# A change to a kernel

A Trainium2 kernel in raw Bass. Each change is traced through the code before it is run; then its result is given, and at the end why.

## The inputs

From the reference program:

~~~python
D_MODEL = 1024
BATCH = 1
SEQ = 512
DEPTH = 2
N_SUB = 3
HALF_STEP = 0.5
D_FF = 2816
CONV_WIDTH = 4
EPS = 1e-6
LRU_WIDTH = D_MODEL
LRU_HEADS = 8
LRU_BLOCK = LRU_WIDTH // LRU_HEADS
LRU_C = 8.0
SSD_WIDTH = D_MODEL
SSD_HEADDIM = 64
SSD_HEADS = SSD_WIDTH // SSD_HEADDIM
SSD_GROUPS = 2
SSD_STATE = 128
SSD_CHUNK = 128
SSD_CONV_DIM = SSD_WIDTH + 2 * SSD_GROUPS * SSD_STATE
HYB_SPLITS = (LRU_WIDTH, 2 * LRU_WIDTH, 2 * LRU_WIDTH + SSD_WIDTH, 2 * LRU_WIDTH + SSD_WIDTH + SSD_CONV_DIM)
HYB_IN = HYB_SPLITS[-1] + SSD_HEADS
HYB_OUT = LRU_WIDTH + SSD_WIDTH
MLSTM_WIDTH = 2 * D_MODEL
MLSTM_HEADS = 4
MLSTM_HEADDIM = MLSTM_WIDTH // MLSTM_HEADS
MLSTM_QKV_BLOCK = 4
MLSTM_CHUNK = 64
N_EVEN = (DEPTH + 1) // 2
N_ODD = DEPTH // 2
DEPTH_2 = 1
HEAD_DIM = 64
ATTN_GROUPS = ((128, 1), (512, 4), (2048, 16))
ATTN_HEADS_PER_GROUP = 4
ATTN_HEADS = ATTN_HEADS_PER_GROUP * len(ATTN_GROUPS)
ATTN_WIDTH = ATTN_HEADS * HEAD_DIM
ATTN_BLOCK = 128
ROPE_THETA = 500000.0
def setup_inputs(seed=0):
    out = dict(first_inputs(seed))
    for name, value in second_inputs(seed + 1).items():
        if name != "x":
            out[name + "_2"] = value
    return out
def setup_inputs(seed=0):
    import zlib
    import numpy as np
    out = dict(_drawn_inputs(seed))
    spreads = {}
    factors = {'lru_ba': 8.0,
     'lru_bx': 8.0,
     'ssd_conv_b': 2.992,
     'ssd_d': 3.202,
     'mlstm_conv_b': 3.139,
     'mlstm_norm_g': 2.741,
     'mlstm_skip': 4.074,
     'norm_mix_post_2': 3.839,
     'norm_ffn_pre_2': 3.513,
     'norm_ffn_post_2': 4.148,
     'iclr_a0_2': 5.989,
     'gn_w_2': 4.386,
     'gn_b_2': 8.0}
    for name, (base, spread) in spreads.items():
        noise = np.random.default_rng([zlib.crc32(name.encode()), seed]).standard_normal(out[name].shape)
        drawn = base * np.exp(spread * noise) if base else spread * noise
        out[name] = __import__('jax').numpy.asarray(drawn.astype(out[name].dtype))
    for name, factor in factors.items():
        out[name] = (out[name] * factor).astype(out[name].dtype)
    return out
~~~

## The kernel

This version passes the check below. Parts that the changes do not touch are left out, as marked.

~~~python
from contextlib import ExitStack, contextmanager, nullcontext
import numpy as np
import concourse.bass as bass
from concourse import mybir
F32 = mybir.dt.float32
F32R = mybir.dt.float32r
I32 = mybir.dt.int32
ALU = mybir.AluOpType
ACT = mybir.ActivationFunctionType
AX_X = mybir.AxisListType.X
P = 128
S = 512
NT = S // P
D = 1024
# ... lines 15 to 32 left out
XBC = DC + 2 * SSD_G
# ... lines 34 to 209 left out
def gemm(K, w, kb, n_tiles, nxt, mm, pe_wait, act_evac=None, dve_evac=None, turn=4, post=None, side=None, head=None, squares=None, fetched=RING, fetch=RING, aside=None, slots_free=None, dve_first=None, unroll=False, pe_more=None, pool_work=None, sp_more=None, dve_lead=None, ready_k=None, begun=0, ahead=0):
# ... lines 211 to 942 left out
def norm(K, name, src, gain, gate, squares=None, store=None):
# ... lines 944 to 946 left out
    with one_block(K) as block:
# ... lines 948 to 968 left out
        def _(dve):
            v = nc.vector
            v.tensor_tensor(K.gain[:], gain, gate, ALU.mult).then_inc(K.x_written.sem, 1)
# ... lines 972 to 983 left out
def swiglu(K, name, w_gu, w_down, nxt, head, gate, ada=None, double=False, follow=None):
# ... lines 985 to 1023 left out
    project(K, w_down, KB_MAX, 2, mm2, nxt, gate, 0.5, Squares(K, name, K.arena + 2 * FC * S * 4, gain="final_g" if double else None, vacated=vacated),
# ... lines 1025 to 1028 left out
def project(K, w, kb, tpo, mm, nxt, gate, half, squares, turn=4, side=None, ready=None, follow=None):
# ... lines 1030 to 1056 left out
    def coefficients(dve):
        dve.wait_ge(free.sem, free(0))
        dve.wait_ge(K.ada_out.sem, K.ada_out(0))
        nc.vector.tensor_scalar(K.coef[:], gate, 1.0, half, ALU.add, ALU.mult).then_inc(K.coef_done.sem, 1)
# ... lines 1061 to 1095 left out
def stream_out(K, w, n, nxt, act_evac, dve_evac=None, post=None, head=None, squares=None, fetched=RING, fetch=RING, aside=None, slots_free=None, ready=None, bank0=0, unroll=False, pe_more=None, pool_work=None, sp_more=None, ready_k=None, begun=0, ahead=0):
# ... lines 1097 to 1103 left out
    gemm(K, w, DC, n, nxt, mm, pe_wait, act_evac, dve_evac, post=post, head=head, squares=squares,
         fetched=fetched, fetch=fetch, aside=aside, slots_free=slots_free, unroll=unroll, pe_more=pe_more, pool_work=pool_work, sp_more=sp_more, ready_k=ready_k, begun=begun, ahead=ahead)
# ... lines 1106 to 1135 left out
LENT = [("bc", "rot", DC), ("eb", "turned", 2 * DC), ("arg", "sine", 2 * NT * DC), ("ex", "qk", DC), ("mask", "vt_mm", DC), ("xt", "vt", DC),
        ("xdt", "s_mm", 2 * DC), ("st_mm", "masked", DC), ("state", "max", (2 * NT - 3) * DC), ("y_mm", "nb", DC), ("yt", "p", DC),
        ("y", "l", DC), ("cd", "pt_mm", DC), ("th", "pt", DC), ("sq", "pv", DC), ("sq_added", "o", DC + 1), ("hi_l", "ml_mm", DC),
        ("lo_l", "rows", DC), ("n_sum", "e", 1), ("n_root", "bc", 1), ("n_rs", "fin", 1), ("n_row", "hi", 1), ("scaled", "zeroed", DC), ("hi_s", "trig", DC)]
def hybrid(K, nxt, head, gate):
# ... lines 1141 to 1169 left out
    GA, MA = A + GATE * CH, B + DC * CH
# ... lines 1171 to 1173 left out
    state = K.at("ssd_state", [P, NT - 1, P], F32, MA)
# ... lines 1175 to 1407 left out
    def back_pe(pe, p):
# ... lines 1409 to 1421 left out
        for hd, rows in halves:
            for c in range(1, NT):
                last = pe_mm(K.ps[Y][rows, c * P:(c + 1) * P], state[:, c - 1, rows], part(eb[:, hd, :], c), start=False, stop=True, skip_group_check=True)
# ... lines 1425 to 1437 left out
    def state_dve(dve, p):
        dve.wait_ge(st_mm, p + 1)
        v.tensor_copy(state[:, 0, :], K.ps[ST][:, 0:P]).then_inc(state_done, 1)
        for c in range(1, NT - 1):
            dve.wait_ge(state_done, STATES * p + 1 + 2 * (c - 1))
            for hd in range(2):
                cols = slice(hd * SSD_P, (hd + 1) * SSD_P)
                v.scalar_tensor_tensor(state[:, c, cols], state[:, c - 1, cols], edec[:, c, 2 * p + hd:2 * p + hd + 1],
# ... lines 1446 to 1574 left out
    def coefficients(dve):
        dve.wait_ge(free.sem, free(0))
        dve.wait_ge(K.ada_out.sem, K.ada_out(0))
        v.tensor_scalar(K.coef[:], gate, 1.0, None, ALU.add).then_inc(K.coef_done.sem, 1)
# ... lines 1579 to 1587 left out
def mlstm(K, nxt, head, gate, follow=None):
# ... lines 1589 to 1655 left out
    project(K, d["w_mdown"], DC, 2, mm, nxt, gate, 1.0, Squares(K, "ml", A, vacated=(lo_done, MLC)), follow=follow,
# ... lines 1657 to 1699 left out
def ml_heads(K, M):
    nc, mm = K.nc, K.nc.tensor.matmul
    names = ("gate_mm", "gate_rows", "gate_tok", "softplus", "abs", "exp", "lf_tr", "i_tr", "i_row", "lf_row", "F", "m", "r", "c_row", "col_tr", "em", "ccol",
             "y_mm", "y", "v_mm", "v", "vc", "rb_mm", "arg", "ex", "causal", "s_mm", "s", "den_mm", "den", "num_mm", "sq", "sq_sum", "ss_mm", "var", "root",
# ... lines 1704 to 1725 left out
    def after(eng, name, n):
        eng.wait_ge(N[name].sem, N[name](n))
# ... lines 1728 to 1740 left out
    with one_block(K) as block:
        @block.tensor
        def _(pe):
# ... lines 1744 to 1787 left out
            def scores(h, parts):
                after(pe, "v", 4 * h + 4)
                for sb in parts:
                    for c in range(HC):
                        last = mm(score_bank(sb), y[:, c, tok(sb)], xc[HC * h + c][:, sb * P:], start=c == 0, stop=c == HC - 1)
                    sig(last, "s_mm")
# ... lines 1794 to 1945 left out
        def _(dve):
# ... lines 1947 to 1988 left out
            def weighted(h, parts):
                for sb in parts:
                    after(dve, "causal", 4 * h + sb + 1)
                    after(dve, "s_mm", 4 * h + (sb + 1 if sb < 2 else 4))
# ... lines 1993 to 2018 left out
            def normed(h, parts):
                after(dve, "spr", h + 1)
                for c in parts:
                    sig(w.scalar_tensor_tensor(squares_of(h)[:, c, :], K.ps[c][:], K.cols[:, gcol + HC * h + c:gcol + HC * h + c + 1], spr[:], ALU.mult, ALU.mult), "nrm")
# ... lines 2023 to 2033 left out
            for h in range(1, ML_H):
# ... lines 2035 to 2040 left out
                normed(h - 1, (0, 1, 2))
                weighted(h, (2, 3))
                normed(h - 1, (3,))
# ... lines 2044 to 2049 left out
            normed(ML_H - 1, range(HC))
# ... lines 2051 to 2056 left out
def second_block(K, head):
# ... lines 2058 to 2121 left out
    with one_block(K) as block:
        @block.tensor
        def _(pe):
            pe.wait_ge(at.n["fin"].sem, at.n["fin"](1))
            early.tile(pe, 0)
        @block.sync
        def _(sp):
            sp.wait_ge(at.n["fin"].sem, at.n["fin"](2))
# ... lines 2130 to 2202 left out
    norm(K, "n2p", mix, col(K, "mix_post", 0, 8), gate=gt1, squares=Squares(K, "x2", K.h_at + 4 * S * 4))
# ... lines 2204 to 2253 left out
    norm(K, "n2f", f, col(K, "ffn_post", 0, 8), gate=gt2, store=K.stored)
# ... lines 2255 to 2273 left out
class Attention:
# ... lines 2275 to 2367 left out
    def pe(self, pe, t):
# ... lines 2369 to 2396 left out
        if u is not None:
            pe.wait_ge(n["qk"].sem, n["qk"](2 * u + 2))
            for hd in range(2):
# ... lines 2400 to 2402 left out
                last.then_inc(n["s_mm"].sem, 1)
# ... lines 2404 to 2451 left out
    def dve(self, dve, t):
# ... lines 2453 to 2469 left out
        if u is not None:
            g, c, wide = u // 2, u % 2, self.wide(u)
            own = self.masks[:, 1 if g == 2 else 0, :]
            for hd in range(2):
# ... lines 2474 to 2476 left out
                dve.wait_ge(n["s_mm"].sem, n["s_mm"](2 * u + hd + 1))
# ... lines 2478 to 2518 left out
    def sum_dve(self, dve, c):
# ... lines 2520 to 2526 left out
        v.tensor_tensor(o[0], o[0], o[2], ALU.add).then_inc(n["fin"].sem, 1)
    def split_act(self, act):
        for c in range(2):
            act.wait_ge(self.n["fin"].sem, self.n["fin"](c + 1))
# ... lines 2531 to 2585 left out
RWKV_FETCH = 2
RWKV_DECAY = -float(np.exp(-0.5))
def low_rank(K):
    raw = K.w_raw_at + RWKV_FETCH * SLOT_BYTES
    return [K.at(f"rw_{n}", [P, P], F32, raw + 5 * S * 4 + m * P * 4) for m, n in enumerate(("w_lora", "w_gate"))]
def rwkv(K, lora, rkv, base, w_low, first_loaded, early):
    nc, d = K.nc, K.dram
    at = [base]
    def sb(name, shape):
        t = K.at("rw_" + name, shape, F32, at[0])
        at[0] += (int(np.prod(shape[1:])) * 4 + 31) // 32 * 32
        return t
    raw = K.w_raw_at + RWKV_FETCH * SLOT_BYTES
    spare = [raw + n * S * 4 for n in range(5)] + [a + SLOT_BYTES + n * S * 4 for a in (K.w_hi_at, K.w_lo_at) for n in range(2)]
    def away(name, shape):
        return K.at("rw_" + name, shape, F32, spare.pop(0))
    L, NC = CHUNK, S // CHUNK
    masks = sb("masks", [P, 9 * L + 2 * P])
    log_w, a, kkn = (sb(n, [P, S]) for n in ("logw", "a", "kk"))
    kc, bc, ac, rc = ([sb(name, [P, S]), away(name + "1", [P, S])] for name in ("k", "b", "a_dec", "r"))
    w_lora, w_gate = w_low
    solve, bt = sb("a_tok_akT", [P, 2, 2, NT, L]), sb("b_tok", [P, NT, P])
    vt, kt = ([sb(f"{n}{x}", [P, NT, P]) for x in range(2)] for n in ("v_tok", "k_tok"))
    abT_T, rbk = sb("abT_T", [P, 2, NT, 2, L]), sb("rbkT", [P, 2, 2, NT, L])
    at_, akT = solve[:, 0], solve[:, 1]
    g = away("g", [P, S])
    TT = away("TT", [P, NT, 2, L])
    W = away("W", [P, 2, NT, L])
    off0, off1 = (away(n, [P, NT, 2, L]) for n in ("off0", "off1"))
    abT, T, rbT, rkT = abT_T[:, 0], abT_T[:, 1], rbk[:, :, 0], rbk[:, :, 1]
    off, akv = (off0, off1), akT
    xu = (kkn.rearrange("p (n t k) -> p n t k", n=2, t=NT), akT)
    q, G, Hs, sh = sb("q", [P, S]), sb("G", [P, NC, HD]), sb("H", [P, NC, HD]), sb("sh", [P, NC, HD])
    ysq = sb("ysq", [P, S])
    mid, pm, ka1 = sb("mid", [P, NC]), sb("pm", [P, NC]), sb("ka1", [P, DC])
    rn, rs = sb("rn", [P, NC]), sb("rs", [P, NC])
    pp = [sb(f"pp{x}", [P, NC]) for x in range(2)]
    assert at[0] <= K.arena_end, at[0] - K.arena_end
    strict, pair, causal, eye = (masks[:, n * L:(n + 1) * L] for n in range(4))
    strict_pair = masks[:, 0:2 * L].rearrange("p (n k) -> p n k", n=2)
    level = [masks[:, (4 + n) * L:(5 + n) * L] for n in range(LEVELS)]
    scan = K.at("rw_scan", [P, S // 2], F32, K.w_hi_at + SLOT_BYTES + 2 * S * 4)
    same, centre = masks[:, 9 * L:9 * L + P], masks[:, 9 * L + P:9 * L + 2 * P]
# ... lines 2629 to 2635 stand in the diff
    STEPS = NC - 2
    PER = {"lora": 2, "sig": 2, "kk": 1, "sq": 1, "ss": 1, "ssm": 1, "root": 1, "rn": 1, "rn_mm": 1, "kkn": 1, "akk": 1, "cs": 2, "mid": 1, "cen": 1, "exc": 1,
           "k2a": 1, "k2b": 1, "rk": 1, "rk_mm": 1, "bonus": 1, "exp": 4, "pp": 1, "rdec": 1, "adec": 1, "kdec": 1, "bdec": 1,
           "tr": 3, "tok": 3, "bt_mm": 1, "bt": 1, "score": 3, "mask": 6, "eye": 1, "off": LEVELS, "w_mm": LEVELS, "w": LEVELS,
           "dT": LEVELS - 1, "dTT": 1, "T": 2 * (LEVELS - 1), "turned": LEVELS, "TT": LEVELS + 1, "akv_mm": 1, "akv": 1, "xu_mm": 1, "xu0": 1, "xu1": 1,
           "qy_mm": 1, "gh_mm": 1, "q": 2, "h": 2, "g": 2, "s_mm": STEPS, "s": STEPS, "y_mm": 1, "y": 2, "ctr": 1, "yc": 1, "ysq": 1,
           "var": 1, "varm": 1, "deviation": 1, "rs": 1, "rs_mm": 1, "gate_mm": 1, "gate": 1, "yn": 2, "out": 1}
    N = {n: K.count("rw_" + n) for n in PER}
    def sig(ins, name):
        ins.then_inc(N[name].sem, 1)
    def after(eng, i, name, n):
        eng.wait_ge(N[name].sem, PER[name] * i + n)
    loaded, ka_done = K.sem("rw_loaded"), K.sem("rw_ka")
    w_loaded = [K.sem(f"rw_w_loaded{x}") for x in range(2)]
    def flat(x):
        return x.rearrange("p h t k -> p (h t k)")
    def tiles(x):
        return x.rearrange("p t k -> p (t k)")
    def by(x, n):
        return x.rearrange("p (t k) -> p t k", t=n)
    def all_blocks(mask):
        return mask[:, None, None, :].to_broadcast([P, 2, NT, L])
    def of_head(bank):
        return bank.rearrange("p (n t k) -> p n t k", n=2, t=NT)
    def natural(x, u):
        return x.rearrange("p (t u k) -> p t u k", t=NT, u=2)[:, :, u, :]
    def half(x, lv, second):
        return x.rearrange("p e (n h b) -> p e n h b", h=2, b=2 << lv)[:, :, :, second, :]
    def of_tiles(bank):
        return bank.rearrange("p (t u k) -> p t u k", t=NT, u=2)
    def second(x, lv):
        return x.rearrange("p t u (n h b) -> p (t u n) h b", h=2, b=2 << lv)[:, :, 1, :]
    def by_head(x):
        return x.rearrange("p h t k -> p h (t k)")
    def chunk(n, i):
        return rkv[:, n * DC + i, :]
    def cols(c):
        return slice(c * L, (c + 1) * L)
    ORDER = ((0, 0), (1, 1), (1, 0), (0, 1))
    with nc.Block() as block:
        @block.sync
        def _(sp):
            sp.dma_start(masks[:], d["rwkv_masks"]).then_inc(loaded, 16)
# ... lines 2679 to 2701 left out
        def _(pool):
            gp = nc.gpsimd
            def key_rate(i, x):
                after(pool, i, "k2a", 1)
                sig(gp.tensor_tensor(kc[x][:], kc[x][:], chunk(1, i), ALU.mult), "k2b")
            def unit_rate(i, x):
                after(pool, i, "kkn", 1)
                after(pool, i, "k2a", 1)
                sig(gp.tensor_tensor(a[:], a[:], kkn[:], ALU.mult), "akk")
            def decayed(i, x):
                after(pool, i, "exp", 4)
                after(pool, i, "rk", 1)
                sig(gp.tensor_tensor(kc[x][:], kc[x][:], bc[x][:], ALU.mult), "kdec")
                after(pool, i, "pp", 1)
                sig(gp.tensor_tensor(rc[x][:], rc[x][:], chunk(0, i), ALU.mult), "rdec")
            def turn(i):
                for lv in range(LEVELS):
                    after(pool, i, "mask", 2)
                    if lv >= 2:
                        after(pool, i, "w_mm", lv - 1)
                    sig(gp.tensor_tensor(off[lv % 2][:], abT, level[lv][:, None, None, :].to_broadcast([P, NT, 2, L]), ALU.mult), "off")
                if i + 1 < DC:
                    key_rate(i + 1, (i + 1) % 2)
                    unit_rate(i + 1, (i + 1) % 2)
                    decayed(i + 1, (i + 1) % 2)
            key_rate(0, 0)
            unit_rate(0, 0)
            decayed(0, 0)
            pool.wait_ge(loaded, 16)
            early.multiplied(pool, 1)
            for i in range(DC):
                turn(i)
        @block.tensor
        def _(pe):
            mm = nc.tensor.matmul
            def lora_products(i):
                if i:
                    after(pe, i - 1, "mask", 1)
                pe.wait_ge(w_loaded[0], 16 * i) if i else pe.wait_ge(*first_loaded)
                sig(mm(FA[:], w_lora[0:HD, :], lora[0:HD, 0, :], start=True, stop=True), "lora")
                if i > 1:
                    after(pe, i - 2, "bt", 1)
                elif i:
                    after(pe, 0, "mask", 2)
                sig(mm(FB[:], w_lora[HD:P, :], lora[HD:P, 0, :], start=True, stop=True), "lora")
# ... lines 2747 to 2753 stand in the diff
            def spread(bank, r):
                for t in range(NT):
                    for hd, hr in enumerate(heads):
                        one = r[:, 2 * t + hd:2 * t + hd + 1].to_broadcast([P, HD])
                        last = mm(bank[hr, t * P:(t + 1) * P], one, K.ident, start=True, stop=True)
                return last
            def key_norms(i):
                after(pe, i, "rn", 1)
                sig(spread(FA, rn), "rn_mm")
            def bonus_sum(i, x):
                after(pe, i, "rk", 1)
                if i:
                    after(pe, i - 1, "mask", 6)
                sig(mm(FB[:], same, ysq[:], start=True, stop=True), "rk_mm")
            def tokens(bank, src, name):
                for t in range(NT):
                    last = nc.tensor.transpose(bank[:, t * P:(t + 1) * P], src[:, t * P:(t + 1) * P], K.ident)
                sig(last, name)
            def values_keys(i, x):
                after(pe, i, "bonus", 1)
                after(pe, i, "kkn", 1)
                tokens(FA, chunk(2, i), "tr")
                after(pe, i, "kdec", 1)
                tokens(FB, kc[x], "tr")
            def rate_tokens(i, x):
                if i:
                    after(pe, i - 1, "xu0", 1)
                    after(pe, i - 1, "xu1", 1)
                for t in range(NT):
                    for u, hd in ORDER:
                        hr = heads[hd]
                        last = mm(Db[u][hr, cols(t)], ac[x][hr, cols(2 * t + u)], K.ident[hr, hr], start=True, stop=True)
                sig(last, "tr")
            def step_tokens(i, x):
                if i + 1 < DC:
                    after(pe, i + 1, "mask", 2)
                tokens(FB, bc[x], "bt_mm")
            def scores(n, a_, b_):
                for t in range(NT):
                    for u, hd in ORDER:
                        hr, c = heads[hd], cols(2 * t + u)
                        last = mm(F[hd][chunk_rows[u], cols(n * NT + t)], a_[hr, c], b_[hr, c], start=True, stop=True)
# ... lines 2796 to 2830 left out
                after(pe, i, "w", lv + 1)
                after(pe, i, "TT", lv + 1)
                if lv < LEVELS - 1:
                    for t in range(NT):
                        for u, hd in ORDER:
                            hr = heads[hd]
                            last = mm(Db[hd][chunk_rows[u], cols(t)], TT[hr, t, u, :], W[hr, u, t, :], start=True, stop=True)
                    sig(last, "dT")
                else:
                    for t in range(NT):
                        for u, hd in ORDER:
                            hr = heads[hd]
                            last = mm(XT[lv][hr, cols(2 * t + u)], W[hr, u, t, :], TT[hr, t, u, :], start=True, stop=True)
                    sig(last, "dTT")
            def state(i, c):
                if c == 1:
                    after(pe, i, "q", 2)
                    after(pe, i, "h", 2)
                    after(pe, i, "g", 2)
                else:
                    after(pe, i, "s", c - 1)
                s = Hs[:, 0, :] if c == 1 else sh[:, c, :]
                if c < NC - 1:
                    for hr in heads:
                        last = mm(SB[hr, cols(c)], G[hr, c, :], s[hr, :], start=True, stop=True)
                    sig(last, "s_mm")
                for hr in heads:
                    last = mm(QY[c % 2][hr, cols(NT + c // 2)], s[hr, :], q[hr, cols(c)], start=False, stop=True, skip_group_check=True)
                if c == NC - 1:
                    sig(last, "y_mm")
            def centred(i):
                after(pe, i, "y", 2)
                after(pe, i, "s", STEPS)
                sig(mm(SB[:], centre, chunk(2, i), start=True, stop=True), "ctr")
            def variance(i):
                after(pe, i, "ysq", 1)
                for t in range(NT):
                    last = mm(VB[:, 2 * t:2 * t + 2], ysq[:, t * P:(t + 1) * P], head_cols, start=True, stop=True)
                sig(last, "var")
            def gate(i):
                after(pe, i, "yc", 1)
                pe.wait_ge(w_loaded[1], 16 * i) if i else pe.wait_ge(*first_loaded)
# ... lines 2873 to 2888 stand in the diff
                for t in range(NT):
                    for u, hd in ORDER:
                        ur = chunk_rows[u]
                        last = mm(F[u][heads[hd], cols(t)], akT[ur, hd, t, :], vt[x][ur, t, heads[hd]], start=True, stop=True)
                sig(last, "akv_mm")
            def solved(i):
                after(pe, i, "akv", 1)
                after(pe, i, "TT", LEVELS + 1)
                for t in range(NT):
                    for u, hd in ORDER:
                        hr = heads[hd]
                        last = mm(of_head(Db[hd][chunk_rows[u], :])[:, :, t, :], TT[hr, t, u, :], solve[hr, :, u, t, :], start=True, stop=True)
                sig(last, "xu_mm")
            def pieces(t, u, hd):
                ur, hr = chunk_rows[u], heads[hd]
                return ur, hr, xu[hd][ur, 0, t, :], xu[hd][ur, 1, t, :]
            def read_products(i, x):
                after(pe, i, "xu0", 1)
                after(pe, i, "xu1", 1)
                after(pe, i, "mask", 6)
                if i == 0:
                    pe.wait_ge(early.out, 4)
                for t in range(NT):
                    for u, hd in ORDER:
                        ur, hr, x_, u_ = pieces(t, u, hd)
                        mm(QY[u][hr, cols(t)], x_, rbT[ur, hd, t, :], start=t == 0, stop=True, skip_group_check=True)
                for t in range(NT):
                    for u, hd in ORDER:
                        ur, hr, x_, u_ = pieces(t, u, hd)
                        mm(QY[u][hr, cols(NT + t)], u_, rbT[ur, hd, t, :], start=False, stop=False, skip_group_check=True)
                for t in range(NT):
                    for u, hd in ORDER:
                        ur, hr, x_, u_ = pieces(t, u, hd)
                        last = mm(QY[u][hr, cols(NT + t)], vt[x][ur, t, hr], rkT[ur, hd, t, :], start=False, stop=True, skip_group_check=True)
                sig(last, "qy_mm")
            def state_products(i, x):
                if i + 1 < DC:
# ... lines 2926 to 2931 stand in the diff
                        ur, hr, x_, u_ = pieces(t, u, hd)
                        mm(GH[u][hr, cols(NT + t)], bt[ur, t, hr], u_, start=t == 0, stop=False, skip_group_check=True)
                for t in range(NT):
                    for u, hd in ORDER:
                        ur, hr, x_, u_ = pieces(t, u, hd)
                        last = mm(GH[u][hr, cols(NT + t)], kt[x][ur, t, hr], vt[x][ur, t, hr], start=False, stop=True, skip_group_check=True)
                for t in range(NT):
                    for u, hd in ORDER:
                        ur, hr, x_, u_ = pieces(t, u, hd)
                        last = mm(GH[u][hr, cols(t)], x_, bt[ur, t, hr], start=False, stop=True, skip_group_check=True)
                sig(last, "gh_mm")
            def start(i):
                lower(i, 0)
                turned(i, 0)
# ... lines 2946 to 2951 stand in the diff
                    lower(i, lv)
                    if lv == 1 and fin:
# ... lines 2954 to 2962 stand in the diff
                    if lv == 1:
                        key_scores(i, x, nxt)
# ... lines 2965 to 2983 stand in the diff
                    state(i - 1, NC - 1)
                solved(i)
                if nxt:
                    first_scores(i + 1, 1 - x)
                if fin:
                    centred(i - 1)
                if nxt:
                    rate_tokens(i + 1, 1 - x)
                if fin:
                    variance(i - 1)
                read_products(i, x)
                if nxt:
                    start(i + 1)
# ... lines 2997 to 3004 stand in the diff
            pe.wait_ge(loaded, 16)
            key_squares(0, 0)
            early.chunks(pe, 1, 3, 3)
            after(pe, 0, "sig", 1)
            key_norms(0)
            early.chunks(pe, 1, 6, 1)
            bonus_sum(0, 0)
            early.chunks(pe, 1, 7, 1)
            after(pe, 0, "sig", 2)
            values_keys(0, 0)
            first_scores(0, 0)
            rate_tokens(0, 0)
            start(0)
            for i in range(DC):
                turn(i)
            for c in range(1, NC):
                state(DC - 1, c)
                if c < NC - 1:
                    early.chunks(pe, 2, c - 1, 1)
            early.chunks(pe, 2, 6, 2)
            centred(DC - 1)
            early.chunks(pe, 3, 0, 2)
            variance(DC - 1)
            gate(DC - 1)
            early.chunks(pe, 3, 2, 2)
            deviations(DC - 1)
            early.chunks(pe, 3, 4, 4)
        @block.scalar
        def _(act):
            A = nc.scalar.activation
            w0, a0 = K.cols_at["w0"][0], K.cols_at["a0"][0]
            def keys(i, x):
                if i:
                    after(act, i - 1, "akk", 1)
                    after(act, i - 1, "adec", 1)
                if i > 1:
                    after(act, i - 2, "gh_mm", 1)
                k_k = col(K, "k_k", i)
                sig(A(ac[x][:], chunk(1, i), ACT.Square, scale=k_k), "sq")
                sig(A(kkn[:], chunk(1, i), ACT.Copy, scale=k_k), "kk")
            def rates(i):
                after(act, i, "lora", 1)
# ... lines 3047 to 3067 left out
            def centred(i):
                after(act, i, "ctr", 1)
                sig(A(ysq[:], SB[:], ACT.Square), "ysq")
            def kept(i):
                sig(A(chunk(2, i), SB[:], ACT.Copy), "yc")
            def gate(i):
# ... lines 3074 to 3076 left out
                sig(A(g[:], SB[:], ACT.Copy), "gate")
            def deviations(i):
                after(act, i, "varm", 1)
                sig(A(rs[:], rs[:], ACT.Sqrt), "deviation")
# ... lines 3081 to 3092 left out
            def grown(i, lv):
                after(act, i, "w_mm", lv + 1)
                sig(A(by_head(W[:]), both_D[:, :, 0:NT * L], ACT.Copy), "w")
                after(act, i, "turned", lv + 1)
                if lv:
                    sig(A(second(TT, lv - 1), second(of_tiles(XT[lv]), lv - 1), ACT.Copy), "TT")
                else:
                    sig(A(flat(TT[:]), XT[0][:], ACT.Copy), "TT")
            def turn(i):
                x, fin, nxt = i % 2, i > 0, i + 1 < DC
                if nxt:
                    rates(i + 1)
                for lv in range(1, LEVELS):
                    grown(i, lv)
                    if lv == 1 and fin and nxt:
# ... lines 3108 to 3118 left out
                if fin:
# ... lines 3120 to 3125 left out
                if fin:
                    centred(i - 1)
                if nxt:
                    rate_tokens(i + 1, 1 - x)
                if fin:
                    kept(i - 1)
                    deviations(i - 1)
                if nxt:
                    grown(i + 1, 0)
                step_tokens(i)
                if fin:
                    gate(i - 1)
            keys(0, 0)
            early.hi(act, 2)
            rates(0)
            early.keep(act, 0)
            norms(0)
            decays(0, 0)
            early.keep(act, 1)
            tokens(0, 0)
            rate_tokens(0, 0)
            keys(1, 1)
            grown(0, 0)
            for i in range(DC):
                turn(i)
            after(act, DC - 1, "gh_mm", 1)
            early.hi(act, 3)
            outputs(DC - 1)
            centred(DC - 1)
            kept(DC - 1)
            gate(DC - 1)
            deviations(DC - 1)
            early.hi(act, 4)
        @block.vector
        def _(dve):
            v = nc.vector
            def colv(n, i):
                return col(K, n, i)
            def decay_sum(i, x):
                after(dve, i, "sig", 1)
                for h in range(2):
                    part = slice(h * S // 2, (h + 1) * S // 2)
                    sig(v.tensor_tensor_scan(bc[x][:, part], scan[:], log_w[:, part], 0.0, ALU.mult, ALU.add), "cs")
                after(dve, i, "cs", 2)
                sig(v.tensor_copy(mid[:], by(bc[x][:], NC)[:, :, L // 2 - 1]), "mid")
# ... lines 3171 to 3177 stand in the diff
                sig(v.reciprocal(rn[:], rn[:]), "rn")
            def key_rate(i, x):
                after(dve, i, "sig", 2)
                sig(v.tensor_scalar(kc[x][:], a[:], colv("k_a", i), ka1[:, i:i + 1], ALU.mult, ALU.add), "k2a")
            def centre_sums(i, x):
                after(dve, i, "mid", 1)
                sig(v.tensor_tensor(by(bc[x][:], NC), by(bc[x][:], NC), mid[:, :, None].to_broadcast([P, NC, L]), ALU.subtract), "cen")
                after(dve, i, "cen", 1)
                after(dve, i, "ss", 1)
                sig(v.tensor_tensor(ac[x][:], bc[x][:], log_w[:], ALU.subtract), "exc")
            def bonus_terms(i, x):
                after(dve, i, "k2b", 1)
                sig(v.scalar_tensor_tensor(ysq[:], chunk(0, i), colv("r_k", i), kc[x][:], ALU.mult, ALU.mult), "rk")
            def unit_keys(i):
                after(dve, i, "rn_mm", 1)
                after(dve, i, "kk", 1)
                sig(v.tensor_tensor(kkn[:], kkn[:], FA[:], ALU.mult), "kkn")
            def bonus(i):
                after(dve, i, "rk_mm", 1)
                sig(v.tensor_tensor(chunk(1, i), FB[:], chunk(2, i), ALU.mult), "bonus")
            def step_scales(i, x):
                after(dve, i, "exp", 2)
                if i > 1:
                    after(dve, i - 2, "s", STEPS)
                sig(v.tensor_tensor(pp[x][:, 0:NC - 1], by(rc[x][:], NC)[:, 0:NC - 1, L - 1], pm[:, 1:NC], ALU.mult), "pp")
            def decayed_rate(i, x):
                after(dve, i, "exp", 4)
                after(dve, i, "kkn", 1)
                sig(v.scalar_tensor_tensor(ac[x][:], kkn[:], -1.0, ac[x][:], ALU.mult, ALU.mult), "adec")
            def decayed_step(i, x):
                after(dve, i, "akk", 1)
                after(dve, i, "kdec", 1)
                sig(v.tensor_tensor(bc[x][:], bc[x][:], a[:], ALU.mult), "bdec")
            def first_scores(i):
                after(dve, i, "score", 1)
                for hd in range(2):
                    sig(v.tensor_tensor(abT_T[:, :, :, hd, :], of_head(F[hd][:]), strict_pair[:, :, None, :].to_broadcast([P, 2, NT, L]), ALU.mult), "mask")
                after(dve, i, "mask", 2)
                sig(v.tensor_tensor(T, T, eye[:, None, None, :].to_broadcast([P, NT, 2, L]), ALU.add), "eye")
            def key_scores(i):
                after(dve, i, "score", 2)
                for hd in range(2):
                    sig(v.tensor_tensor(akT[:, hd], by(F[hd][:, 0:NT * L], NT), strict[:, None, :].to_broadcast([P, NT, L]), ALU.mult), "mask")
            def read_scores(i):
                after(dve, i, "score", 3)
                for hd in range(2):
                    sig(v.tensor_tensor(rbk[:, hd], of_head(F[hd][:]), all_blocks(causal), ALU.mult), "mask")
            def state(i, x, c):
                after(dve, i, "s_mm", c)
                sig(v.scalar_tensor_tensor(sh[:, c + 1, :], SB[:, cols(c)], pp[x][:, c:c + 1], Hs[:, c, :], ALU.mult, ALU.add), "s")
            def variance(i):
                after(dve, i, "var", 1)
                sig(v.tensor_scalar(rs[:], VB[:, 0:NC], 1.0 / HD, GN_EPS, ALU.mult, ALU.add), "varm")
            def scales(i):
                after(dve, i, "deviation", 1)
                sig(v.reciprocal(rs[:], rs[:]), "rs")
            def normed(i):
                after(dve, i, "rs_mm", 1)
                after(dve, i, "yc", 1)
                sig(v.scalar_tensor_tensor(chunk(2, i), chunk(2, i), colv("gn_w", i), RSTD[:], ALU.mult, ALU.mult), "yn")
            def gated(i):
                after(dve, i, "yn", 1)
                sig(v.scalar_tensor_tensor(chunk(2, i), chunk(2, i), colv("gn_b", i), chunk(1, i), ALU.add, ALU.add), "yn")
                after(dve, i, "yn", 2)
                after(dve, i, "gate", 1)
                sig(v.tensor_tensor(chunk(0, i), chunk(2, i), g[:], ALU.mult), "out")
            def reads(i, x):
                after(dve, i, "qy_mm", 1)
                for u in range(2):
                    sig(v.tensor_tensor(natural(q[:], u), natural(rc[x][:], u), by(QY[u][:, 0:NT * L], NT), ALU.add), "q")
            def state_terms(i, x):
                after(dve, i, "gh_mm", 1)
                for u in range(2):
                    n = NT - u
                    scale = pp[x].rearrange("p (t u) -> p t u", u=2)[:, 0:n, u:u + 1].to_broadcast([P, n, HD])
                    sig(v.tensor_tensor(natural(tiles(Hs[:]), u)[:, 0:n], by(GH[u][:, NT * L:], NT)[:, 0:n], scale, ALU.mult), "h")
            def state_maps(i, x):
                after(dve, i, "gh_mm", 1)
                for u in range(2):
                    sig(v.tensor_tensor(natural(tiles(G[:]), u), by(GH[u][:, 0:NT * L], NT), eye[:, None, :].to_broadcast([P, NT, HD]), ALU.add), "g")
            def grown(i, lv):
                after(dve, i, "dT", lv + 1)
                for hd in range(2):
                    z = half(T[:, :, hd, :], lv, 0)
                    sig(v.tensor_tensor(z, z, half(by(Db[hd][:, 0:NT * L], NT), lv, 0), ALU.add), "T")
            def inverse(i):
                after(dve, i, "dTT", 1)
                z = second(TT, LEVELS - 1)
                sig(v.tensor_tensor(z, z, second(of_tiles(XT[LEVELS - 1]), LEVELS - 1), ALU.add), "TT")
            def turn(i):
# ... lines 3268 to 3288 stand in the diff
                    centre_sums(i + 1, 1 - x)
                if fin:
                    state(i - 1, 1 - x, 3)
                read_scores(i)
                grown(i, 3)
                if fin:
                    state(i - 1, 1 - x, 4)
                if nxt:
                    key_scale(i + 1)
                    bonus_terms(i + 1, 1 - x)
# ... lines 3299 to 3309 stand in the diff
                after(dve, i, "xu_mm", 1)
                sig(v.tensor_copy(xu[1].rearrange("p n t k -> p (n t k)"), Db[1][:]), "xu1")
                if nxt:
                    first_scores(i + 1)
                if fin:
                    variance(i - 1)
# ... lines 3316 to 3321 stand in the diff
            key_sum(0)
            key_rate(0, 0)
            key_scale(0)
            centre_sums(0, 0)
            unit_keys(0)
            bonus_terms(0, 0)
            step_scales(0, 0)
            bonus(0)
            decayed_rate(0, 0)
            decayed_step(0, 0)
            dve.wait_ge(loaded, 16)
            early.multiplied(dve, 1)
            first_scores(0)
            for i in range(DC):
                turn(i)
            state_terms(DC - 1, (DC - 1) % 2)
            state_maps(DC - 1, (DC - 1) % 2)
            gated(DC - 2)
            for c in range(1, NC - 1):
                state(DC - 1, (DC - 1) % 2, c)
            early.lo(dve, 3)
            variance(DC - 1)
            scales(DC - 1)
            early.lo(dve, 4)
            normed(DC - 1)
            gated(DC - 1)
def mod(K, layer, sub, which):
    a = layer * 72 + sub * 24 + which * 8
    return K.mods[:, a:a + 8]
def terms(K, layer, sub):
    return col(K, "norm_g", layer * 24 + sub * 8, 8), mod(K, layer, sub, 1), mod(K, layer, sub, 0)
def build(nc, dram, plan=None):
    with ExitStack() as ctx:
        K = setup(nc, ctx, dram)
        K.prod_done = K.count("prod_done")
        K.conv_step = K.count("conv_step")
        d = dram
        heads = {"f00": (d.get("gu00"), DC), "hyb": (d["w_hyb"][0:DC] if "w_hyb" in d else None, DC), "f01": (d.get("gu01"), DC),
                 "f10": (d.get("gu10"), DC), "ml": (d.get("w_xm"), DC), "f11": (d.get("gu11"), DC), "b2": (d.get("w_attn"), DC)}
        plan = plan or ["f00", "hyb", "f01", "f10", "ml", "f11", "final", "b2"]
        K.stored = K.sem("out_stored")
        open_block(K)
        places = {"f00": (0, 0), "hyb": (0, 1), "f01": (0, 2), "f10": (1, 0), "ml": (1, 1), "f11": (1, 2)}
        follow = None
        for n, step in enumerate(plan):
# ... lines 3367 to 3379 left out
            gate = mod(K, layer, sub, 2)
            if step == "hyb":
                with stage(K):
                    hybrid(K, nxt, head, gate)
            elif step == "ml":
                with stage(K):
                    mlstm(K, nxt, head, gate, follow)
            else:
# ... lines 3388 to 3390 left out
                swiglu(K, step, d[f"gu{layer}{s}"], d[f"dn{layer}{s}"], nxt, head, gate, ada, double=step == "f11", follow=follow)
# ... lines 3392 to 3398 left out
def layout(I):
# ... lines 3400 to 3428 left out
    gate, x_lru, z, xbc = w_in[:, :D], w_in[:, D:2 * D], w_in[:, 2 * D:3 * D], w_in[:, 3 * D:3 * D + XBC * P]
    out["w_hyb"] = tiles_of(np.concatenate([x_lru, xbc, gate, z], axis=1), DC)
# ... lines 3431 to 3500 left out
~~~

## The check

Each version is built for the chip and then run in the instruction-level simulator with its race detector on. The run must end, and the outputs must be finite and agree with the reference within bounds. A version can fail by a data race, a semaphore race, a deadlock, NaN or inf, wrong values, a read of memory that it has not written, or a refusal by the build. The simulator fills memory that was never written with NaN and refuses most reads of bytes that still belong to an earlier tile. The race detector takes semaphore waits and drains, with what follows from them, as order. Queue order serves between TensorE's matmuls and transposes, except in the row-tile case below; on another engine it does not order a compute instruction's write after an earlier compute instruction's read, whatever the distance. It also counts as data races, when nothing orders them, two engines on one PSUM bank and 32-partition quadrant, reads included; two matmuls from different row tiles of one tiling mode into one bank and quadrant; and two Pool instructions in which different Q7 cores both read or both write the same 16 partitions, the cores being counted from each operand's start partition. A wait on an engine's compute instruction covers its earlier compute instructions. Most reads of SBUF or PSUM bytes last written under another tensor's name are refused, padding included.

## Change 1, to the kernel above

~~~diff
--- before.py
+++ after.py
@@ -2629,7 +2629,7 @@
     head_cols = same[:, 0:P:HD]
     SB, VB, Db, QY = K.ps[0], K.ps[1], (K.ps[2], K.ps[3]), (K.ps[4], K.ps[5])
     F = FA, FB = K.ps[6], K.ps[7]
-    GH, RSTD = (SB, VB), SB
+    GH, RSTD = (SB, VB), VB
     both_D, both_F, XT = K.ps_pair[2], K.ps_pair[6], (VB, FB, VB, VB, VB)
     heads = [slice(0, HD), slice(HD, P)]
     chunk_rows = heads
@@ -2747,7 +2747,7 @@
             def key_squares(i, x):
                 after(pe, i, "sq", 1)
                 if i > 1:
-                    after(pe, i - 2, "s", 1)
+                    after(pe, i - 2, "g", 2)
                 for t in range(NT):
                     last = mm(SB[:, 2 * t:2 * t + 2], ac[x][:, t * P:(t + 1) * P], head_cols, start=True, stop=True)
                 sig(last, "ss")
@@ -2873,16 +2873,16 @@
                 sig(mm(SB[:], w_gate[:], lora[:, 1, :], start=True, stop=True), "gate_mm")
             def deviations(i):
                 after(pe, i, "rs", 1)
-                after(pe, i, "gate", 1)
                 sig(spread(RSTD, rs), "rs_mm")
             def key_scores(i, x, nxt):
                 if nxt:
                     after(pe, i + 1, "sig", 2)
                 sig(scores(0, kc[x], ac[x]), "score")
-            def read_scores(i, x):
+            def step_scores(i, x):
                 after(pe, i, "rdec", 1)
                 after(pe, i, "akv", 1)
                 scores(0, bc[x], rc[x])
+            def read_scores(i, x):
                 sig(scores(1, kc[x], rc[x]), "score")
             def keyed_values(i, x):
                 after(pe, i, "mask", 4)
@@ -2926,6 +2926,7 @@
                     after(pe, i + 1, "TT", 1)
                 after(pe, i, "bt", 1)
                 if i:
+                    after(pe, i - 1, "gate", 1)
                     after(pe, i - 1, "yn", 1)
                 for t in range(NT):
                     for u, hd in ORDER:
@@ -2946,6 +2947,8 @@
             def turn(i):
                 x, fin, nxt = i % 2, i > 0, i + 1 < DC
                 grow(i, 0)
+                if i > 1:
+                    deviations(i - 2)
                 if nxt:
                     lora_products(i + 1)
                 for lv in range(1, LEVELS):
@@ -2954,9 +2957,13 @@
                         state_products(i - 1, 1 - x)
                     turned(i, lv)
                     if lv == 2:
+                        if nxt:
+                            key_squares(i + 1, 1 - x)
                         keyed_values(i, x)
                     if lv > 2 and fin:
-                        state(i - 1, 3 * lv - 6)
+                        state(i - 1, 2 * lv - 3)
+                    if lv == 3:
+                        read_scores(i, x)
                     if lv == 4 and nxt:
                         bonus_sum(i + 1, 1 - x)
                     grow(i, lv)
@@ -2965,19 +2972,17 @@
                     if lv == 2:
                         if fin:
                             state(i - 1, 1)
-                        if nxt:
-                            key_squares(i + 1, 1 - x)
+                        step_scores(i, x)
                         if fin:
                             state(i - 1, 2)
-                        read_scores(i, x)
                     if lv == 3:
                         if fin:
                             state(i - 1, 4)
                         if nxt:
                             after(pe, i, "mask", 5)
                             key_norms(i + 1)
-                        if fin:
-                            state(i - 1, 5)
+                    if lv == 4 and fin:
+                        state(i - 1, 6)
                 if nxt:
                     values_keys(i + 1, 1 - x)
                 if fin:
@@ -2997,8 +3002,8 @@
                 step_tokens(i, x)
                 if fin:
                     gate(i - 1)
+                if not nxt:
                     deviations(i - 1)
-                if not nxt:
                     state_products(i, x)
             lora_products(0)
             early.chunks(pe, 1, 0, 3)
@@ -3171,7 +3176,7 @@
             def key_sum(i):
                 after(dve, i, "ss", 1)
                 if i > 1:
-                    after(dve, i - 2, "s_mm", 2)
+                    after(dve, i - 2, "s_mm", 1)
                 sig(v.tensor_scalar(rn[:], SB[:, 0:NC], 1e-24, None, ALU.max), "ssm")
             def key_scale(i):
                 after(dve, i, "root", 1)
@@ -3268,21 +3273,22 @@
                 x, fin, nxt = i % 2, i > 0, i + 1 < DC
                 grown(i, 0)
                 if i > 1:
+                    normed(i - 2)
                     gated(i - 2)
-                if nxt:
-                    decay_sum(i + 1, 1 - x)
-                grown(i, 1)
-                key_scores(i)
                 if fin:
                     state_terms(i - 1, 1 - x)
                     state_maps(i - 1, 1 - x)
+                grown(i, 1)
+                key_scores(i)
                 if nxt:
-                    key_rate(i + 1, 1 - x)
+                    decay_sum(i + 1, 1 - x)
                 grown(i, 2)
+                if nxt:
+                    key_sum(i + 1)
                 if fin:
                     state(i - 1, 1 - x, 1)
                 if nxt:
-                    key_sum(i + 1)
+                    key_rate(i + 1, 1 - x)
                 if fin:
                     state(i - 1, 1 - x, 2)
                 if nxt:
@@ -3299,11 +3305,12 @@
                     unit_keys(i + 1)
                 if fin:
                     state(i - 1, 1 - x, 5)
-                    state(i - 1, 1 - x, 6)
                 if nxt:
                     step_scales(i + 1, 1 - x)
+                    bonus(i + 1)
                     decayed_rate(i + 1, 1 - x)
-                    bonus(i + 1)
+                if fin:
+                    state(i - 1, 1 - x, 6)
                 inverse(i)
                 if nxt:
                     decayed_step(i + 1, 1 - x)
@@ -3316,6 +3323,7 @@
                 reads(i, x)
                 if fin:
                     scales(i - 1)
+                if not nxt:
                     normed(i - 1)
             early.lo(dve, 2)
             decay_sum(0, 0)
~~~

### Trace

1. Hunks in the diff's order.
   - `RSTD` moves from `SB` (bank 0) to `VB` (bank 1).
   - `key_squares` waits on "g" 2 instead of "s" 1 of `i - 2`.
   - `deviations` loses its "gate" wait. `read_scores` splits into `step_scores` (no signal) and `read_scores`.
   - `state_products` gains a wait on "gate" of `i - 1`.
   - PE `turn`: `deviations(i - 2)` comes after `grow(i, 0)`; `key_squares`, the score halves and the state steps 3 to 6 shift; `deviations(i - 1)` stays at the end of the last turn only.
   - `key_sum` waits on "s_mm" 1 instead of 2.
   - DVE `turn`: `normed(i - 2)`, `state_terms`/`state_maps`, `decay_sum`, `key_sum`, `key_rate`, `bonus` and state step 6 move; `normed(i - 1)` runs at the end only when there is no next turn.

2. `RSTD` in `VB`. Does `spread(RSTD, rs)` overwrite a live `VB`? `start(i)` ran `turned(i, 0)` into `XT[0]` = `VB`, and ACT copies it out under "TT". `grow(i, 0)` has `after(pe, i, "TT", lv + 1)`, so at lv = 0 the copy is complete before `deviations(i - 2)`. DVE `normed(i - 2)` reads `VB` and signals "yn". The next `VB` writer, `state_products(i - 1)`, waits on "yn" 1 of `i - 2`. Closed by that wait.

3. `deviations` without "gate". Bank `SB` now holds `gate_mm` of `i - 2` until ACT copies it to `g`. The next PE write to `SB` is `state_products(i - 1)`, where `after(pe, i - 1, "gate", 1)`, called with `i - 1`, waits on "gate" of `i - 2`. Closed. Coverage of indices: turns 2 to 7 give `deviations` 0 to 5, the end of turn 7 gives 6, and the tail gives 7. DVE `normed` follows the same indices.

4. `rs` lives longer. Can DVE `variance(i - 1)` write `rs` while PE still reads it for `deviations(i - 2)`? It waits on "var" of `i - 1`, signalled by a later PE matmul of the same turn. A wait on that instruction covers the earlier spread. Closed.

5. `key_squares(i + 1)` writes `SB[:, 0:16]`. At i = 1 the call has argument 2 and waits on "g" 2 of item 0, so both DVE readings of `GH[0]` (`state_terms` before `state_maps`) are complete. `state(0, 1)` then writes `SB` columns 64 to 127. `key_sum(2)` waits on "ss" and "s_mm" 1 of item 0, so it reads bank 0 after that write. PE `state(0, 2)` waits on "s" 1, a DVE instruction issued after `key_sum(2)`. No bank conflict; closed by "s" 1.

6. DVE order at the head of `turn(i)`. Does `state_terms(i - 1)` before `grown(i, 1)` block? It needs "gh_mm" of `i - 1`. PE issues `state_products(i - 1)` in the lv == 1 pass, after `lower(i, 1)` and before `grow(i, 1)`, so it does not need DVE's `grown(i, 1)`. Its "yn" wait is met by `normed(i - 2)`, already issued. The body of `lower` is left out, but DVE has already finished `grown(i, 0)` by then. No cycle appears in the printed lines.

7. Split scores. `step_scores` keeps the waits on "rdec" and "akv", and it stands before `read_scores` in PE order. "score" still rises three times per item, the third from `scores(1, ...)`. That signal covers the earlier half. DVE `read_scores` follows state step 3; PE issues `state(i - 1, 3)` (2 * 3 - 3) and then `read_scores`. The order agrees.

8. State steps on PE. For item `i - 1`: 1 and 2 at lv 2, 3 and 4 at lv 3, 5 (2 * 4 - 3) and 6 at lv 4, 7 after the loop. Step c waits on "s" c - 1. Each step appears once. `key_norms(i + 1)` waits on "rn", which DVE issues after step 4 and before step 5. The order agrees so far.

9. DVE end of the state steps. The new order is
   `state(i - 1, 1 - x, 5)`, then `step_scales(i + 1, 1 - x)`, `bonus(i + 1)`, `decayed_rate(i + 1, 1 - x)`, and only then `state(i - 1, 1 - x, 6)`.
   Both `step_scales(i + 1)` and `state(i - 1)` use `pp[1 - x]`: the first writes columns 0 to 6, and step 6 reads column `pp[x][:, 6:7]`. Does the write come before the read?

10. The guard in `step_scales` decides it: `if i > 1: after(dve, i - 2, "s", STEPS)`. With chunks of L = 64 (`T`'s half-views and the `HD` pairing with `eye` agree with this), NC = 8 and STEPS = NC - 2 = 6; the tail's `range(1, NC - 1)` likewise gives six steps.
    - Trip i = 0: argument 1, so no wait; `fin` is false. It passes.
    - Trip i = 1: x = 1, argument 2, and the guard is taken. The wait is on "s" at 6 * 0 + 6 = 6.
    - What has raised "s" by then? Before the loop, nothing. In turn 1, DVE issued `state(0, 0, c)` for c = 1, 2, 3, 4, 5, one increment each. The value is at most 5.
    - The sixth increment is `state(0, 0, 6)`, which stands after `step_scales(2, 0)` on the same DVE queue. The Trainium skill states that VectorE's queue is strict FIFO, so this instruction cannot overtake the wait.

11. Could another engine supply the sixth increment? `sig(..., "s")` appears in the DVE `state` function, and each name has its own count `K.count("rw_" + n)`. `PER` gives "s" exactly STEPS per item, all six from that function. PE's `state(0, 7)` only waits on "s" 6. The finding does not depend on the exact chunk size: the wait is for the last step, and the last step has been moved behind it.

12. Consequence on the other engines. PE can issue `state(0, 6)` after `grow(1, 4)`, since "s" 5 is reached, and then stops at the latest at `state(0, 7)`, on "s" 6. Pool and ACT stall once they need "pp", "bonus" or "adec" of item 2. DVE remains at the wait for ever.

13. Remaining places. `bonus(i + 1)` ahead of `decayed_rate` waits on "rk_mm", which PE issues at lv 4 before `grow(i, 4)`; harmless alone. The end of turn 7 runs `scales(6)`, `normed(6)` against PE `deviations(6)`; consistent. The tail's `deviations(7)` writes `VB` after "rs" of item 7, so `variance`'s `VB` reading is complete.

14. Weighing. The bank move, the `key_squares` move and the score split close on printed waits. The unguarded form of step 9 would have been an overwritten `pp`, but the guard turns it into a wait by DVE on its own later instruction. It is met in turn 1 on every schedule, before any output of this block is complete. The forecast is a deadlock.

Verdict before the run: it deadlocks (chance of passing: 2 in 100).

### Result

The version deadlocked.

~~~text
DeadlockException: Deadlock detected!
simulate(): machine quiescent with 14 timeline(s) still parked — deadlock:
  Core 0: DVE waits for an instruction of its own.
  The program has branches, so an instruction said to be still to come may never run.
  Core 0: DVE is stuck at I-21635 (TensorTensor, kernel.py:3207): rw_s (Sem214) is 5 and must be >= 6. DVE I-21642 (TensorScalarPtr, kernel.py:3232) would add 1, but comes 4 instructions after this wait, on the same engine; 42 more instructions would add to it.
  Core 0: SP is stuck at I-16300 (DMACo
~~~

## Trying a fix

Step 10 found it: I-21635 is the TensorTensor in `step_scales`, which needs `rw_s` at 6 and sees 5; I-21642, on the same DVE, is state step 6. `step_scales` has to follow that step; `bonus` and `decayed_rate` may stay ahead. The message is cut at SP.

~~~diff
--- before.py
+++ after.py
@@ -3307,9 +3307,10 @@
                     state(i - 1, 1 - x, 5)
                 if nxt:
-                    step_scales(i + 1, 1 - x)
                     bonus(i + 1)
                     decayed_rate(i + 1, 1 - x)
                 if fin:
                     state(i - 1, 1 - x, 6)
+                if nxt:
+                    step_scales(i + 1, 1 - x)
                 inverse(i)
                 if nxt:
~~~

`step_scales` now follows the sixth increment of "s". Step 6 needs "s_mm" 6, which PE issues after `grow(i, 4)`; nothing printed on that path needs "pp". Pool signals "kdec" before it waits on "pp", and `decayed_step` needs only "akk" and "kdec". `bonus` waits on "rk_mm", issued before `grow(i, 4)`. The risk is in left-out ACT and PE waits, and in a race elsewhere in the change that the deadlock hid. Chance of passing: 82 in 100.

The patched version passed the check.

The run confirms that the deadlock is gone, and the check finds no second fault behind it; the patched version was not run on a chip. The patch cures the fault, giving up only the place of `step_scales` ahead of step 6. The forecast's "nothing printed on that path needs "pp"" holds only for "pp" of item i + 1, which the moved call signals: `step_scores(i, x)` waits on "rdec" of item i, hence on "pp" of item i, signalled one turn earlier.

## Why change 1 failed

A wait for a count that only later instructions of the same queue can raise is never met. The counts come from the code, and the Trainium skill's PSUM page supplies the other half: the VectorE queue is strict FIFO. Before the change, state step 6 stood directly ahead of `step_scales`, so the guard on `pp` was met whenever it was reached.

A chip would hang too, because the wait can never be met.

The trace in hindsight. The forecast was right, and steps 10 and 11 decided it. The patched version bears them out: with `step_scales` behind step 6 the check passes.

Step 8 is false in one place: "Step c waits on "s" c - 1". For c = 1 the code waits on "q" 2, "h" 2 and "g" 2 instead; the conclusion is untouched.

Step 5 gives a wrong width. With NT = 4, `key_squares` writes `SB[:, 0:8]`, not `SB[:, 0:16]`; columns 64 to 127 are clear of it either way. Step 1 says that state steps 3 to 6 shift on PE, but steps 3 and 4 keep their places around `grow(i, 3)`; only 5 and 6 move.

Step 12's bound, "at the latest at `state(0, 7)`", holds, but PE cannot get that far: it stops at the latest at `values_keys(2, 0)`, which waits on "bonus" of item 2; DVE issues that after the blocked `step_scales`.

Step 10 inferred L = 64 and NC = 8 because the definition of `CHUNK` is left out; the 6 in the message supports STEPS = 6. Step 6 rested on the left-out body of `lower`; the passing run shows no cycle there.

To carry over. When an instruction that raises a count is moved later on its engine's queue, or a wait is moved ahead of it, look for a wait on that count among the instructions it now follows on the same queue. Then count the increments that can still arrive without passing that wait, those of other engines included.
